# A change to a kernel

A Trainium2 kernel in Tile. Each change is traced through the code before it is run; then its result is given, and at the end why.

## The inputs

From the reference program:

~~~python
D_MODEL = 1024
BATCH = 1
SEQ = 1024
DEPTH = 1
GRID_W = 64
CTX_LEN = 256
D_MIX = D_MODEL
HEAD_DIM = 64
RW_W = D_MIX // 4
RW_H = RW_W // HEAD_DIM
RW_DH = HEAD_DIM
RW_LW = 64
RW_LA = 64
RW_LG = 128
NA_W = D_MIX // 2
NA_H = NA_W // HEAD_DIM
NA_KR = 8
NA_KC = 16
SC_W = D_MIX - RW_W - NA_W
SC_K = 3
PEER_H = 8
PEER_NKEYS = 128
PEER_N = PEER_NKEYS * PEER_NKEYS
PEER_DQ = 256
PEER_TOPK = 16
PEER_CHUNK = 128
NORM_EPS = 1e-6
GN_EPS = 64e-5
NEG_INF = -1e30
IN_SPLITS = (RW_W, RW_W, RW_W, 2 * RW_LW, 2 * RW_LA, RW_LG, NA_W, NA_W, NA_W, SC_W, SC_W, SC_W)
D_IN = sum(IN_SPLITS)
kernel_name = 'hybrid_rwkv7_natten_shortconv_peer_dit'
_drawn_inputs = setup_inputs
def setup_inputs(seed: int = 0) -> dict:
    key = jax.random.key(seed)
    keys = iter(jax.random.split(key, 32))
    nrm = lambda shape, std: std * jax.random.normal(next(keys), shape, jnp.float32)
    L, D = DEPTH, D_MODEL
    return {
        'x': nrm((BATCH, SEQ, D), 1.0),
        'c': nrm((BATCH, D), 1.0),
        'ctx': nrm((BATCH, CTX_LEN, D), 1.0),
        'c_ctx': nrm((D,), 1.0),
        'ada_w': nrm((L, D, 6 * D), 0.5 * D ** -0.5),
        'ada_b': nrm((L, 6 * D), 0.02),
        'norm1_g': 1.0 + nrm((L, D), 0.02),
        'norm2_g': 1.0 + nrm((L, D), 0.02),
        'w_in': nrm((L, D, D_IN), D ** -0.5),
        'rw_w0': jnp.linspace(-5.0, 1.0, RW_W, dtype=jnp.float32) + nrm((L, 2, RW_W), 0.1),
        'rw_w_up': nrm((L, 2, RW_LW, RW_W), 0.5 * RW_LW ** -0.5),
        'rw_a0': nrm((L, 2, RW_W), 0.1),
        'rw_a_up': nrm((L, 2, RW_LA, RW_W), 0.5 * RW_LA ** -0.5),
        'rw_g_up': nrm((L, RW_LG, RW_W), RW_LG ** -0.5),
        'rw_k_k': 0.85 + nrm((L, RW_W), 0.05),
        'rw_k_a': 1.0 + nrm((L, RW_W), 0.05),
        'rw_r_k': nrm((L, RW_H, RW_DH), 0.1),
        'rw_lnx_g': 1.0 + nrm((L, RW_W), 0.02),
        'na_rpb': nrm((L, NA_H, 2 * NA_KR - 1, 2 * NA_KC - 1), 0.1),
        'sc_conv_w': nrm((L, SC_K, SC_W), SC_K ** -0.5),
        'w_out': nrm((L, D_MIX, D), D_MIX ** -0.5),
        'peer_q_w': nrm((L, D, PEER_H * PEER_DQ), D ** -0.5),
        'peer_sub_keys': nrm((L, PEER_H, 2, PEER_NKEYS, PEER_DQ // 2), (PEER_DQ // 2) ** -0.5),
        'peer_u': nrm((L, PEER_N, D), D ** -0.5),
        'peer_v': nrm((L, PEER_N, D), PEER_TOPK ** -0.5),
        'final_g': 1.0 + nrm((D,), 0.02),
    }
def setup_inputs(seed=0):
    import zlib
    import numpy as np
    out = dict(_drawn_inputs(seed))
    spreads = {}
    factors = {'ctx': 2.719,
     'ada_b': 2.822,
     'norm1_g': 6.633,
     'norm2_g': 64.0,
     'rw_w_up': 64.0,
     'rw_a0': 64.0,
     'rw_a_up': 14.946,
     'rw_k_k': 64.0,
     'rw_k_a': 64.0,
     'rw_lnx_g': 64.0,
     'na_rpb': 64.0,
     'final_g': 7.633,
     'c_ctx': 3.387,
     'rw_w0': 8.0,
     'peer_q_w': 3.221,
     'peer_sub_keys': 3.247,
     'peer_u': 3.934,
     'peer_v': 3.206}
    for name, (base, spread) in spreads.items():
        noise = np.random.default_rng([zlib.crc32(name.encode()), seed]).standard_normal(out[name].shape)
        drawn = base * np.exp(spread * noise) if base else spread * noise
        out[name] = jnp.asarray(drawn.astype(out[name].dtype))
    for name, factor in factors.items():
        out[name] = (out[name] * factor).astype(out[name].dtype)
    return out
~~~

## The kernel

This version passes the check below. Parts that the changes do not touch are left out, as marked.

~~~python
# ... lines 1 to 3 stand in the diff
import concourse.tile as tile
from concourse import mybir
from concourse._compat import with_exitstack
F32 = mybir.dt.float32
F32R = mybir.dt.float32r
BF16 = mybir.dt.bfloat16
I32 = mybir.dt.int32
U32 = mybir.dt.uint32
AF = mybir.ActivationFunctionType
OP = mybir.AluOpType
AX = mybir.AxisListType
P = 128
D = 1024
KD = D // P
TC = 256
TL = 1024
T = TC + TL
TBLK = ((0, 256), (256, 512), (768, 512))
LBLK = ((256, 512), (768, 512))
NCH = T // 64
E05 = float(np.exp(np.float32(-0.5)))
(C_ID, C_ONE, C_BD) = range(3)
(C_S0, C_I0, C_S1, C_I1, C_L16, C_L32, C_STK, C_M16, C_X0, C_X1) = range(10)
NCST = 13
# ... lines 28 to 37 stand in the diff
    dbg = dbg or {}
    def tap(name, ap):
        if name in dbg:
            nc.sync.dma_start(dbg[name], ap)
    def pool(name, bufs=1, side="left"):
        return tc.tile_pool(name=name, bufs=bufs, side=side, reuse_waits="tile")
    def ppool(name):
        return tc.tile_pool(name=name, bufs=1, space=bass.MemoryType.PSUM, reuse_waits="tile")
    const = ctx.enter_context(pool("const"))
    dram = ctx.enter_context(tc.tile_pool(name="dram", bufs=1, space=bass.MemoryType.DRAM))
# ... lines 48 to 51 left out
    d_k = dram.tile([P, 2, T], F32, name="d_k")
    d_kk = dram.tile([P, 2, T], F32, name="d_kk")
    d_r = dram.tile([P, 2, TL], F32, name="d_r")
    d_lw = dram.tile([P, T], F32, name="d_lw")
    d_la = dram.tile([P, T], F32, name="d_la")
    d_gt = dram.tile([P, 2, TL], F32, name="d_gt")
    d_v = dram.tile([T, 256], F32, name="d_v")
    d_q = dram.tile([P, 4, TL], F32, name="d_q")
    d_kn = dram.tile([P, 4, T], F32, name="d_kn")
    d_vn = dram.tile([T, 512], F32, name="d_vn")
    d_y = dram.tile([P, KD, TL], F32, name="d_y")
    d_ys = dram.tile([P, 2, 16, 64], F32, name="d_ys")
    d_x1 = dram.tile([TL, D], F32, name="d_x1")
    d_h2 = dram.tile([NG, D], F32, name="d_h2")
    d_u = dram.tile([P, 2, TL], F32, name="d_u")
    d_zb = dram.tile([P, 2, TL], F32, name="d_zb")
    d_h = dram.tile([P, KD, T], F32, name="d_h")
    d_sc = dram.tile([8, P, 16, P], F32, name="d_sc")
    d_ge = dram.tile([P * P, TD], F32, name="d_ge")
    d_g = dram.tile([P * P, TD], F32, name="d_g")
    st_w = ExitStack()
    wst = st_w.enter_context(pool("wst", 2, "right"))
# ... lines 74 to 81 stand in the diff
    n1g = cload("n1g", [P, KD], A["norm1_g"])
    xts = []
    for t0, n in TBLK:
        xts.append(sq.tile([P, KD, n], F32, name=f"xt{t0}", bufs=1))
    nc.sync.dma_start(xts[0], A["xT"][:, :, 0:TC])
    modT = const.tile([P, 48, 2], F32, name="modT")
# ... lines 88 to 95 left out
    def rsqrt(pl, dst, ms, n, eps, scale, tag, get=None):
        get = get or (lambda nm: pl.tile([P, n], F32, tag=nm, name=nm, bufs=1))
# ... lines 98 to 101 left out
        nc.vector.scalar_tensor_tensor(t, ms, eps / scale, t, op0=OP.add, op1=OP.mult)
        nc.vector.scalar_tensor_tensor(t, t, -0.5 * scale, y, op0=OP.mult, op1=OP.mult)
        nc.vector.scalar_tensor_tensor(dst, y, 1.5, t, op0=OP.mult, op1=OP.add)
# ... lines 105 to 111 left out
    nc.vector.tensor_scalar(scc, scc, 0.5, 0.5, op0=OP.mult, op1=OP.add)
    nc.vector.tensor_mul(scc, scc, cc)
    st_p = ExitStack()
    pw1 = st_p.enter_context(ppool("pw1"))
    NBANK = {"ra": 2, "rb": 2, "ch": 1, "pj": 3}
# ... lines 117 to 119 left out
    NWB = 2
    def new_h(blk, i):
        for nm in ("hbh", "hbl"):
            HB[nm] = [wst.tile([P, 512], F32R, tag=f"{nm}{k}", name=f"{nm}{k}_{blk[0]}{i}", bufs=1) for k in range(KD)]
    def split_h(k, x_, n):
        h1 = HB["hbh"][k][:, :n]
        nc.scalar.copy(h1, x_)
        nc.gpsimd.tensor_tensor(HB["hbl"][k][:, :n], x_, h1.bitcast(F32), op=OP.subtract)
    def load_h(t0, n, i):
        new_h((t0, n), i)
        for k2 in range(KD // 2):
            hf = wst.tile([P, 2, 512], F32, tag="w", name=f"hf{k2}_{t0}{i}", bufs=NWB)[:, :, :n]
# ... lines 132 to 134 left out
    def load_w(m):
        w = wst.tile([P, KD, P], F32, tag="w", name=f"w{m}", bufs=NWB)
        nc.sync.dma_start(w, A["w_in"][:, m])
        return w
    def split_w(w, name):
        wh = wst.tile([P, KD, P], F32R, tag="wh", name=f"wh{name}", bufs=2)
        nc.scalar.copy(wh, w)
        wl = wst.tile([P, KD, P], F32R, tag="wl", name=f"wl{name}", bufs=2)
        nc.gpsimd.tensor_tensor(wl, w, wh.bitcast(F32), op=OP.subtract)
        return wh, wl
    def sumsq(b):
        n = TBLK[b][1]
        ps = bank(f"ss{b}", "pj")[:, :n]
        for k in range(KD):
            x2 = sq.tile([P, 512], F32, tag="x2", name=f"x2_{b}{k}", bufs=3)[:, :n]
# ... lines 150 to 156 stand in the diff
        return c_
    def ada_rows(pl, m, scbs, bufs):
        w = pl.tile([P, 2, D], F32, tag="awT", name=f"awT{m}", bufs=bufs)
        i = m if m < 8 else m - 8
        nc.sync.dma_start(w, A["ada_wT"][i:i + 2].rearrange("a p d -> p a d"))
        for a in range(2):
            for j, scb in enumerate(scbs):
# ... lines 164 to 170 stand in the diff
        ps = bank(f"ada{m}", "ra")
        for j in range(2):
            for k in range(KD):
                nc.tensor.matmul(ps[:, 2 * j:2 * j + 2], w[:, j, k, :], scc[:, k, :],
                                 start=k == 0, stop=k == KD - 1)
        nc.vector.tensor_add(modT[:, m:m + 2, :], ps[:, :4].rearrange("p (a b) -> p a b", a=2),
                             ab[:, m:m + 2].unsqueeze(2).to_broadcast([P, 2, 2]))
        ada_rows(sq, m - 8, scbs, 4)
    nc.vector.tensor_add(modT[:, 0:8, :], modT[:, 0:8, :], ab[:, 0:8].unsqueeze(2).to_broadcast([P, 8, 2]))
    sc1 = const.tile([P, KD, 2], F32, name="sc1")
    nc.vector.scalar_tensor_tensor(sc1, modT[:, 8:16, :], 1.0,
                                   n1g.unsqueeze(2).to_broadcast([P, KD, 2]), op0=OP.add, op1=OP.mult)
    def normed(b):
        (t0, n), j, x_ = TBLK[b], int(b == 0), xts[b]
        r_ = sq.tile([P, n], F32, name=f"rst{b}", bufs=1)
        rsqrt(sq, r_, ss[b], n, 1e-6, 1.0 / D, f"rn{n}")
        for k in range(KD):
            nc.vector.tensor_mul(x_[:, k, :], x_[:, k, :], r_)
            nc.scalar.activation(x_[:, k, :], x_[:, k, :], AF.Identity, bias=modT[:, k, j:j + 1], scale=sc1[:, k, j:j + 1])
# ... lines 190 to 195 left out
    for b in (1, 2):
        nc.sync.dma_start(xts[b], A["xT"][:, :, TBLK[b][0]:TBLK[b][0] + 512])
        ss.append(sumsq(b))
    n2g = cload("n2g", [P, KD], A["norm2_g"])
    w0t = cload("w0t", [P, 4], A["rw_w0"])
    a0t = cload("a0t", [P, 4], A["rw_a0"])
    kkt = cload("kkt", [P, 2], A["rw_k_k"])
    kat = cload("kat", [P, 2], A["rw_k_a"])
    rkt = cload("rkt", [P, 2], A["rw_r_k"])
    lnx = cload("lnx", [P, 2, 64], A["rw_lnx_g"])
    cvw = cload("cvw", [P, 2, 3], A["sc_conv_w"])
    gup = cload("gup", [P, 256], A["rw_g_up"])
# ... lines 208 to 210 left out
    st_n.close()
    def proj(m, blk, evac):
        wh, wl = split_w(wpre.pop(0) if wpre else load_w(m), m)
        t0, n = blk
        ps = bank(f"pj{m}_{t0}", "pj")
# ... lines 216 to 218 left out
    def stg(name):
        return wst.tile([P, 512], F32, tag="stg", name=name, bufs=4)
    def spill(dst, off=0, func=None, scale=1.0):
        def f(ps, t0, n):
# ... lines 223 to 227 left out
            nc.scalar.dma_start(dst[:, t0 - off:t0 - off + n], s)
        return f
    def spill_tok(dst, c0):
        def f(ps, t0, n):
            s = stg(f"st{t0}")[:, :n]
            nc.scalar.copy(s, ps)
            pt = bank(f"ptk{c0}{t0}", "pj")
# ... lines 235 to 237 left out
            nc.scalar.copy(s2, pt[:, :n])
            nc.scalar.dma_start(dst[t0:t0 + n, c0:c0 + P].rearrange("(j p) c -> p j c", p=P),
                              s2.rearrange("p (j c) -> p j c", c=P))
        return f
    def kev(h):
        def f(ps, t0, n):
            s = stg(f"ks{h}{t0}")[:, :n]
            nc.scalar.copy(s, ps)
# ... lines 246 to 248 left out
            pn = bank(f"kn{h}{t0}", "pj")
            nc.tensor.matmul(pn[:, :n], onbd, s2, start=True, stop=True)
            rs = stg(f"kr{h}{t0}")[:, :n]
            rsqrt(wst, rs, pn[:, :n], n, 1e-12, 1.0, f"kn{n}", stg)
            nc.vector.scalar_tensor_tensor(rs, s, kkt[:, h:h + 1], rs, op0=OP.mult, op1=OP.mult)
            nc.sync.dma_start(d_kk[:, h, t0:t0 + n], rs)
        return f
    def gev(ps, t0, n):
        s = stg(f"sg{t0}")
        nc.scalar.activation(s, ps, AF.Tanh, scale=0.5)
        nc.vector.tensor_scalar(s, s, 0.5, 0.5, op0=OP.mult, op1=OP.add)
        for h in range(2):
            pg = bank(f"pg{h}{t0}", "pj")
            nc.tensor.matmul(pg, gup[:, h * P:(h + 1) * P], s, start=True, stop=True)
            s2 = stg(f"gt{h}{t0}")
            nc.scalar.copy(s2, pg)
            nc.scalar.dma_start(d_gt[:, h, t0 - TC:t0 - TC + n], s2)
    def rwkv_inputs(blk):
        proj(6, blk, spill(d_lw, func=AF.Tanh))
        proj(7, blk, spill(d_la))
        for h in range(2):
            proj(2 + h, blk, kev(h))
            proj(4 + h, blk, spill_tok(d_v, h * P))
        if blk[0]:
# ... lines 273 to 283 stand in the diff
                zc = stg(f"zc{i}{blk[0]}")
                proj(23 + i, blk, lambda ps, t0, n, zc=zc: nc.scalar.copy(zc, ps))
                def uev(ps, t0, n, i=i, zc=zc):
                    nc.vector.tensor_mul(zc, ps, zc)
                    nc.sync.dma_start(d_u[:, i, t0 - TC:t0 - TC + n], zc)
                proj(25 + i, blk, uev)
                proj(21 + i, blk, spill(d_zb[:, i, :], TC))
    rwkv_inputs(TBLK[0])
    st_c = ExitStack()
    cw = st_c.enter_context(pool("cw"))
    cst = cw.tile([P, NCST - 3, P], F32, name="cst")
    nc.sync.dma_start(cst, A["cst"][:, 3:, :])
# ... lines 296 to 299 left out
    nc.sync.dma_start(wup, A["rw_w_up"])
    nc.sync.dma_start(aup, A["rw_a_up"])
# ... lines 302 to 314 left out
    st_g = ExitStack()
    gp = st_g.enter_context(pool("gp"))
# ... lines 317 to 330 left out
    def b2(ap):
# ... lines 332 to 335 left out
    def batch(step, d):
        g = 0 if step == 0 else (step if d == 0 else 5 - step)
        c0, t0, lat = 4 * g, 256 * g, g > 0
# ... lines 339 to 350 left out
        for h in range(2):
            ci = 2 * d + h
            def gt(name, shape, bufs=1, h=h):
                return gp.tile(shape, F32, tag=name, name=f"{name}_{step}{d}{h}", bufs=bufs)
# ... lines 355 to 365 left out
            if last:
                rb = rot("kx", [P, 4, P], 1)
                bps = bank(f"bo{g}{h}", "ra")
                for a in range(2):
                    q_ = slice(64 * a, 64 * a + 64)
                    nc.vector.scalar_tensor_tensor(rb[q_, :, q_], v4(rc)[q_], rkt[q_, h:h + 1], kr_[q_], op0=OP.mult, op1=OP.mult)
                for u in range(4):
                    nc.tensor.matmul(bps[:, 2 * u:2 * u + 2], rb[:, u, :], ones[:, 0:2], start=True, stop=True)
                nc.vector.tensor_mul(bon[:, h], vS, bps[:, 0:8:2].unsqueeze(2).to_broadcast([P, 4, 64]))
            pw = bank(f"wr{step}{ci}", "ra")
            nc.tensor.matmul(pw[:, :256], wup[:, ci, :], lwt[:, 0, :], start=True, stop=True)
            nc.tensor.matmul(pw[:, 256:], aup[:, ci, :], lwt[:, 1, :], start=True, stop=True)
            th, q, at = gt("th", [P, 256]), gt("q", [P, 256]), gt("at", [P, 256])
            x2, x4 = gt("x2", [P, 256]), gt("x4", [P, 256])
            first = nc.scalar.activation(th, pw[:, :256], AF.Tanh, bias=hb[:, ci:ci + 1], scale=0.5)
            for _ in range(2 if step else 0):
                zs = P * TD // 32
# ... lines 383 to 388 left out
            nc.vector.tensor_scalar(th, th, -0.25 * E05, -0.25 * E05, op0=OP.mult, op1=OP.add)
# ... lines 390 to 394 left out
            nc.vector.scalar_tensor_tensor(x2, x2, 1.0, x4, op0=OP.add, op1=OP.mult)
            nc.vector.scalar_tensor_tensor(x2, th, 1.0, x2, op0=OP.add, op1=OP.mult)
            nc.scalar.activation(th, q, AF.Square, bias=1.0)
            nc.scalar.activation(x4, q, AF.Square, bias=1.0, scale=-1.0)
            de, di = gt("de", [P, 4, 65]), gt("di", [P, 4, 65])
# ... lines 400 to 402 left out
            nc.vector.tensor_scalar(at, at, 0.5, 0.5, op0=OP.mult, op1=OP.add)
            at = v4(at)
            pe, pi = gt("pe", [P, 4, 65]), gt("pi", [P, 4, 65])
            sl = slice(None, None, 1 if d == 0 else -1)
            fl = lambda t_: t_.rearrange("p c t -> p (c t)")[:, sl]
            nc.vector.tensor_tensor_scan(fl(pe), fl(de), d1, 0.0, OP.mult, OP.add)
            nc.vector.tensor_tensor_scan(fl(pi), fl(di), d1, 0.0, OP.mult, OP.add)
            inc, exc, inv = pe[:, :, 1 - d:65 - d], pe[:, :, d:64 + d], pi[:, :, 1 - d:65 - d]
            tot = pe[:, :, 64:65] if d == 0 else pe[:, :, 0:1]
            nb, kd = v4(gt("x2", [P, 256])), v4(gt("x4", [P, 256]))
# ... lines 413 to 419 stand in the diff
            nc.gpsimd.tensor_mul(krd[:, :, 0, :], stk4, tot.to_broadcast([P, 4, 64]))
            bb, kb, kx = (rot(n_, [P, 4, P], 1) for n_ in ("bb", "kb", "kx"))
            for a in range(2):
                ps_, cs_ = slice(64 * a, 64 * a + 64), slice(64 * a, 64 * a + 64)
                nc.gpsimd.tensor_mul(bb[ps_, :, cs_], nb[ps_], inv[ps_])
                nc.gpsimd.tensor_mul(kb[ps_, :, cs_], kd[ps_], inv[ps_])
                nc.scalar.copy(kx[ps_, :, cs_], krd[ps_, :, 2, :])
            totb = tot.to_broadcast([P, 4, P])
            bh, kh = gt("bh", [P, 4, P], 2), gt("bh", [P, 4, P], 2)
            nc.gpsimd.tensor_mul(bh, bb, totb)
            nc.gpsimd.tensor_mul(kh, kb, totb)
            p1, p2 = bank(f"p1_{step}{ci}", "ra"), bank(f"p2_{step}{ci}", "ra")
            o_ = 0 if lat else 64
            for lhs, pp_ in ((bb, p1), (kb, p2)):
                for u in range(4):
                    r_ = krd[:, u, 1:3, :].rearrange("p a b -> p (a b)")[:, o_:]
# ... lines 436 to 441 left out
            E, lk = gt("E", [P, 4, P], 3), gt("lk", [P, 4, P])
            bn, gk = gt("bn", [P, 4, 256], 4), gt("gk", [P, 4, P], 4)
            def msk(dst, src, m):
                nc.vector.tensor_mul(bdv(dst), src.unsqueeze(2).to_broadcast([P, 4, 2, 64]), m)
            ex = v4(gt("q", [P, 256]))
            nc.vector.tensor_mul(ex, p1v[:, :, 1, :], cst[:, C_X0 if d == 0 else C_X1, 0:64].unsqueeze(1).to_broadcast([P, 4, 64]))
            nc.vector.tensor_reduce(E16[:, 4 * h:4 * h + 4, :], ex.rearrange("p u (b c) -> p u c b", c=16), op=OP.add, axis=AX.X)
# ... lines 449 to 453 left out
            kt = gt("kt", [P, 4, P], 4)
            rx = gt("rx", [P, 4, 192], 3)
            for src, dst in ((kx, rx[:, :, 0:P]), (bh, bn[:, :, 0:P]), (kh, kt)):
                ps = bank(f"tr_{step}{ci}", "ra")
                for u in range(4):
                    nc.tensor.transpose(ps[:, u * P:(u + 1) * P], src[:, u, :], ident)
                nc.scalar.copy(dst, ps.rearrange("p (c b) -> p c b", c=4))
            ps = bank(f"lkv_{step}{ci}", "ra")
            for u in range(4):
                nc.tensor.matmul(ps[:, u * 64:(u + 1) * 64], lk[:, u, :], vS[:, u, :], start=True, stop=True)
            nc.scalar.copy(rx[:, :, P:], ps[:, :256].rearrange("p (c b) -> p c b", c=4))
            S[h] = dict(E=E, bn=bn, gk=gk, kt=kt, rx=rx, krd=krd, vS=vS, gt=gt)
# ... lines 466 to 472 left out
        for h in range(2):
            s, ci = S[h], 2 * d + h
            gt = s["gt"]
# ... lines 476 to 556 left out
        if not last:
            nc.scalar.copy(y, src)
# ... lines 559 to 564 left out
        if "ysum" in dbg:
            nc.sync.dma_start(dbg["ysum"][:, :, c0 - 4:c0, :], y)
        st_ = gp.tile([P, 4, 8], F32, tag="st", name=f"st{g}", bufs=1)
        mu, va, rs = st_[:, 0, :], st_[:, 1, :], st_[:, 2, :]
        nc.vector.tensor_reduce(mu.rearrange("p (h c) -> p h c", h=2), y, op=OP.add, axis=AX.X)
# ... lines 570 to 574 left out
        nc.vector.tensor_reduce(va, y2, op=OP.add, axis=AX.X)
# ... lines 576 to 578 left out
        for h in range(2):
# ... lines 580 to 583 left out
            ps = bank(f"yo{h}{g}", "rb")
# ... lines 585 to 587 left out
        nc.sync.dma_start(d_y[:, 0:2, tl:tl + 256], gs)
# ... lines 589 to 593 left out
    load_h(*TBLK[2], 0)
    rwkv_inputs(TBLK[2])
    batch(1, 1)
    for step in range(2, 5):
        for d in range(2):
# ... lines 599 to 610 stand in the diff
            nc.vector.memset(u[:, 0:1], 0.0)
            nc.vector.memset(u[:, TL + 1:TL + 2], 0.0)
            nc.sync.dma_start(u[:, 1:TL + 1], d_u[:, i, :])
            nc.sync.dma_start(zb, d_zb[:, i, :])
            s_ = cvp.tile([P, TL], F32, tag="cs", name=f"cs{i}")
            nc.vector.tensor_scalar_mul(s_, u[:, 0:TL], cvw[:, i, 0:1])
            for j in (1, 2):
# ... lines 618 to 653 stand in the diff
            for i, qb in enumerate(qbs):
# ... lines 655 to 668 stand in the diff
                pw = bank(f"pw{hd}{qb}", tags[0])
                nc.tensor.matmul(pw[:, :n1], q_, kh[:, kw:kw + n1], start=True, stop=False)
                nc.tensor.matmul(pw[:, :n1], q_, kl[:, kw:kw + n1], start=False, stop=True)
                pc = bank(f"pc{hd}{qb}", tags[0])
                for c0, kc in ((0, 0), (256, kw + n1)):
                    nc.tensor.matmul(pc[:, c0:c0 + 256], q_, kh[:, kc:kc + 256], start=True, stop=False)
                    nc.tensor.matmul(pc[:, c0:c0 + 256], q_, kl[:, kc:kc + 256], start=False, stop=True)
                nc.vector.tensor_tensor_reduce(s[:, 256:256 + n1], pw[:, :n1], bi[:, :n1], 1.0, NEG, OP.add, OP.max, m2[:, 0:1])
                nc.vector.tensor_reduce(m2[:, 1:2], pc[:, :256], op=OP.max, axis=AX.X)
                nc.vector.tensor_tensor_reduce(s[:, 256 + n1:nt], pc[:, 256:], bi[:, n1:], 1.0, m2[:, 0:1], OP.add, OP.max, m2[:, 2:3])
                nc.vector.tensor_scalar(m2[:, 3:4], m2[:, 1:2], m2[:, 2:3], -1.0, op0=OP.max, op1=OP.mult)
                nc.scalar.activation(s[:, 0:256], pc[:, :256], AF.Exp, bias=m2[:, 3:4], accum_out=m2[:, 4:5])
                nc.scalar.activation(s[:, 256:nt], s[:, 256:nt], AF.Exp, bias=m2[:, 3:4], accum_out=m2[:, 5:6])
# ... lines 682 to 688 stand in the diff
                    for j in range(jn):
                        nc.tensor.transpose(ps[:, j * P:(j + 1) * P], s[:, (j0 + j) * P:(j0 + j + 1) * P], ident)
                    dst = pT[:, j0:j0 + jn, :].rearrange("p a b -> p (a b)")
                    if j0 == 0:
                        nc.scalar.copy(dst, ps[:, :jn * P])
                    else:
# ... lines 695 to 701 stand in the diff
        for i, qb in enumerate(qbs):
            ps = bank(f"yt{qb}", tags[1])
            for f in range(4):
                nc.tensor.transpose(ps[:, f * P:(f + 1) * P], yns[i][:, f * P:(f + 1) * P], ident)
            yt = na.tile([P, 4, P], F32, tag="yt", name=f"yt{qb}", bufs=1)
# ... lines 707 to 712 stand in the diff
        nt = n // P
        def split_w2(src, name):
            w = tp_.tile([P, KD, P], F32, tag="w", name=f"v{name}", bufs=2)
            nc.sync.dma_start(w, src)
            wh = tp_.tile([P, KD, P], F32R, tag="wh", name=f"vh{name}", bufs=2)
            nc.scalar.copy(wh, w)
            wl = tp_.tile([P, KD, P], F32R, tag="wl", name=f"vl{name}", bufs=2)
            nc.gpsimd.tensor_tensor(wl, w, wh.bitcast(F32), op=OP.subtract)
            return wh, wl
        ah = tp_.tile([P, KD, 384], F32R, tag="ah", name=f"ah{gi}")[:, :, :n]
        al = tp_.tile([P, KD, 384], F32R, tag="al", name=f"al{gi}")[:, :, :n]
        x1 = tp_.tile([P, KD, 384], F32, tag="x1", name=f"x1_{gi}")[:, :, :n]
        for k in range(KD):
            nc.sync.dma_start(x1[:, k, :], A["xT"][:, k, TC + f0:TC + f0 + n])
            yk = tp_.tile([P, 384], F32, tag="yk", name=f"yk{gi}{k}", bufs=2)[:, :n]
            nc.sync.dma_start(yk, d_y[:, k, f0:f0 + n])
            nc.scalar.copy(ah[:, k, :], yk)
            nc.vector.tensor_tensor(al[:, k, :], yk, ah[:, k, :].bitcast(F32), op=OP.subtract)
        for m in range(KD):
            wh, wl = split_w2(A["w_out"][:, m], f"o{gi}{m}")
            ps = bank(f"o{gi}{m}", "rb")[:, :n]
            for k in range(KD):
# ... lines 735 to 741 stand in the diff
                    for j in range(4):
                        nc.tensor.transpose(ps[:, j * P:(j + 1) * P], x1[:, q * 4 + j, tt * P:(tt + 1) * P], ident)
                    xr = tp_.tile([P, 512], F32, tag="xr", name=f"xr{gi}{tt}{q}", bufs=2)
                    nc.scalar.copy(xr, ps)
                    nc.scalar.dma_start(dst[t0 + tt * P:t0 + (tt + 1) * P, q * 512:(q + 1) * 512], xr)
        pq = bank(f"s2{gi}", "ra")[:, :n]
        for k in range(KD):
# ... lines 749 to 760 stand in the diff
            nc.vector.tensor_mul(x1[:, k, :], x1[:, k, :], r2)
# ... lines 762 to 769 stand in the diff
            for k in range(KD):
                mm3(ps, (wh[:, k, :], wl[:, k, :]), (ah[:, k, :], al[:, k, :]), k == 0, k == KD - 1)
            keys = tp_.tile([P, P], F32, tag="keys", name=f"keys{gi}{hp2}", bufs=2)
            nc.sync.dma_start(keys, A["keysT"][hp2])
            qh = tp_.tile([P, 384], F32, tag="qh", name=f"qh{gi}{hp2}", bufs=2)[:, :n]
            nc.scalar.copy(qh, ps)
            ps = bank(f"sc{gi}{hp2}", "ra")
            for tt in range(nt):
                nc.tensor.matmul(ps[:, tt * P:(tt + 1) * P], qh[:, tt * P:(tt + 1) * P], keys, start=True, stop=True)
            so = tp_.tile([P, 384], F32, tag="so", name=f"so{gi}{hp2}", bufs=2)[:, :n]
            nc.scalar.copy(so, ps[:, :n])
            nc.scalar.dma_start(d_sc[f0 // P:f0 // P + nt, :, hp2, :].rearrange("t p n -> p t n"),
                                so.rearrange("p (t n) -> p t n", n=P))
            yield
    def topk(tt):
        sct = tk.tile([P, 16, P], F32, tag="sc", name=f"sc{tt}", bufs=2)
        nc.sync.dma_start(sct, d_sc[tt])
        tv = tk.tile([P, 16, 16], F32, tag="tv", name=f"tv{tt}")
        ti = tk.tile([P, 16, 16], U32, tag="ti", name=f"ti{tt}")
        for hp2 in range(16):
# ... lines 790 to 795 left out
            yield
        tf = tk.tile([P, 8, 2, 16], BF16, tag="tf", name=f"tf{tt}")
        nc.scalar.copy(tf.rearrange("p a b c -> p (a b c)"), ti.rearrange("p a b -> p (a b)"))
        tvv = tv.rearrange("p (h s) n -> p h s n", s=2)
        a_, b_ = tvv[:, :, 0, :], tvv[:, :, 1, :]
        cand = tk.tile([P, 8, 50], F32, tag="cand", name=f"cand{tt}")
        cpos = 0
        for i0, i1 in ((0, 1), (1, 2), (2, 3), (3, 4), (4, 5), (5, 8), (8, 16)):
            ni, nj = i1 - i0, 16 // (i0 + 1) if i0 < 8 else 1
            dst = cand[:, :, cpos:cpos + ni * nj].rearrange("p h (i j) -> p h i j", j=nj)
            nc.vector.tensor_add(dst, a_[:, :, i0:i1].unsqueeze(3).to_broadcast([P, 8, ni, nj]),
                                 b_[:, :, 0:nj].unsqueeze(2).to_broadcast([P, 8, ni, nj]))
            cpos += ni * nj
        ts_ = tk.tile([P, 8, 16], F32, tag="ts", name=f"ts{tt}")
        tpx = tk.tile([P, 8, 16], U32, tag="tpx", name=f"tpx{tt}")
# ... lines 811 to 825 left out
        for s0, w_ in zip(starts[1:], widths[1:]):
            e_ = tk.tile([P, P], BF16, tag="e_", name=f"e{tt}{s0}", bufs=2)
            nc.vector.tensor_scalar(e_, pf, float(s0), None, op0=OP.is_ge)
            nc.vector.scalar_tensor_tensor(pb[:, 1, :], e_, -float(w_), pb[:, 1, :], op0=OP.mult, op1=OP.add)
            nc.vector.tensor_add(pb[:, 0, :], pb[:, 0, :], e_)
        yield
        ij = tk.tile([P, 2, 8, 16], F32, tag="ij", name=f"ij{tt}")
        for s in range(2):
            eq = tk.tile([P, P, 16], BF16, tag="eq", name=f"eq{tt}{s}")
            nc.vector.tensor_tensor(eq, pb[:, s, :].unsqueeze(2).to_broadcast([P, P, 16]),
                                    iota.unsqueeze(1).to_broadcast([P, P, 16]), op=OP.is_equal)
            e4 = eq.rearrange("p (h k) n -> p h k n", h=8)
            nc.vector.tensor_mul(e4, e4, tf[:, :, s, :].unsqueeze(2).to_broadcast([P, 8, 16, 16]))
            nc.vector.tensor_reduce(ij[:, s], e4, op=OP.add, axis=AX.X)
            yield
        i_, j_ = (ij[:, s].rearrange("p a b -> p (a b)") for s in range(2))
        if tt < GT:
            nc.vector.scalar_tensor_tensor(idx[:, tt, :], i_, 128.0, j_, op0=OP.mult, op1=OP.add)
        else:
            nc.vector.scalar_tensor_tensor(i_, i_, 128.0, j_, op0=OP.mult, op1=OP.add)
            nc.vector.tensor_scalar(idx[:, tt, :], i_, float(TD), tcol[:, tt:tt + 1], op0=OP.mult, op1=OP.add)
        g_ = gate[:, tt, :].rearrange("p (a b) -> p a b", a=8)
        nc.vector.tensor_sub(g_, ts_, ts_[:, :, 0:1].to_broadcast([P, 8, 16]))
        nc.scalar.activation(g_, g_, AF.Exp)
        gs = tk.tile([P, 8], F32, tag="gs", name=f"gs{tt}")
        nc.vector.tensor_reduce(gs, g_, op=OP.add, axis=AX.X)
# ... lines 852 to 855 left out
    def scatter(tt):
        prev, mine = zfill, []
        for h in range(8):
            cur = []
            for s in range(16 * h, 16 * h + 16):
                st = nc.gpsimd.indirect_dma_start(out=gflat, out_offset=bass.IndirectOffsetOnAxis(ap=idx[:, tt, s:s + 1], axis=0),
                                                  in_=gate[:, tt, s:s + 1], in_offset=None, compute_op=OP.add)
# ... lines 863 to 869 left out
                yield
            prev = cur
            mine += cur
        scats.extend(mine)
        last_scat.extend(prev)
# ... lines 875 to 891 stand in the diff
    ex = st_i.enter_context(pool("ex"))
    g2b = ex.tile([P, D], F32, name="g2b")
    for q in range(2):
        ps = bank(f"g2{q}", "pj")
        for j in range(4):
            k = q * 4 + j
            dg = ex.tile([P, P], F32, tag="dg", name=f"dgx{k}")
            nc.vector.tensor_scalar_mul(dg, ident, modT[:, 40 + k, 0:1])
            nc.tensor.matmul(ps[:, j * P:(j + 1) * P], ones, dg, start=True, stop=True)
        nc.scalar.copy(g2b[:, q * 512:(q + 1) * 512], ps)
    UVB, AHEAD = 7, 4
    def finish(tt, acc):
        x1r = ex.tile([P, D], F32, tag="uv", name=f"x1r_{tt}", bufs=UVB)
        nc.sync.dma_start(x1r, d_x1[tt * P:(tt + 1) * P, :])
        fg = ex.tile([P, D], F32, tag="uv", name=f"fg{tt}", bufs=UVB)
        nc.sync.dma_start(fg, A["final_g"])
# ... lines 908 to 911 left out
        rsqrt(ex, sm[:, 1:2], sm[:, 0:1], 1, 1e-6, 1.0 / D, "fn")
        nc.vector.scalar_tensor_tensor(acc, acc, sm[:, 1:2], fg, op0=OP.mult, op1=OP.mult)
        nc.sync.dma_start(out[tt * P:(tt + 1) * P, :], acc)
    def rows(tab, tt, use):
        q = []
        for s in range(P):
            r = ex.tile([P, D], F32, tag="uv", name=f"r{tab[5:]}{tt}_{s}", bufs=UVB)
            nc.gpsimd.indirect_dma_start(out=r, out_offset=None, in_=A[tab],
                                         in_offset=bass.IndirectOffsetOnAxis(ap=idx[:, tt, s:s + 1], axis=0))
# ... lines 921 to 923 left out
            yield
        for i in range(AHEAD):
            use(P - AHEAD + i, q.pop(0))
    def gathered():
        for tt in range(GT):
            h2 = ex.tile([P, D], F32, tag="h2", name=f"h2_{tt}")
            nc.sync.dma_start(h2, d_h2[tt * P:(tt + 1) * P, :])
            act = ex.tile([P, P], F32, tag="act", name=f"act{tt}", bufs=2)
            yield from rows("peer_u", tt, lambda s, u: nc.vector.tensor_tensor_reduce(
                u, u, h2, 1.0, 0.0, OP.mult, OP.add, act[:, s:s + 1]))
            w = ex.tile([P, P], F32, tag="gw", name=f"gw{tt}", bufs=2)
            nc.scalar.activation(w, act, AF.Gelu_apprx_tanh)
            nc.vector.tensor_mul(w, w, gate[:, tt, :])
            acc = ex.tile([P, D], F32, tag="acc", name=f"acc{tt}")
            def add(s, v):
                if s == 0:
                    nc.vector.tensor_scalar_mul(acc, v, w[:, 0:1])
                else:
                    nc.vector.scalar_tensor_tensor(acc, v, w[:, s:s + 1], acc, op0=OP.mult, op1=OP.add)
            yield from rows("peer_v", tt, add)
# ... lines 944 to 946 left out
    def advance(n):
        while done[0] < n:
            done[0] += 1
            next(gat, None)
    def split(pl, src, shape, tag, name, bufs):
        w = pl.tile(shape, F32, tag=tag, name=name, bufs=2)
        nc.sync.dma_start(w, src)
        wh = pl.tile(shape, F32R, tag=tag + "h", name=name + "h", bufs=bufs)
        nc.scalar.copy(wh, w)
# ... lines 956 to 1005 stand in the diff
            ps = bank(f"ds{e}_{t0}", "pj")[:, :n]
            for k in range(KD):
                mm3(ps, (uh[:, k, :], ul[:, k, :]), (h2h[:, k, t0:t0 + n], h2l[:, k, t0:t0 + n]), k == 0, k == KD - 1)
            nc.scalar.activation(ge[:, t0:t0 + n], ps, AF.Gelu_apprx_tanh)
        nc.scalar.dma_start(d_ge[e * P:(e + 1) * P, :], ge)
    drain(sca)
    drain(srt)
    st_u.close()
    st_b.close()
    st_k.close()
    dn = st_i.enter_context(pool("dn", 1, "right"))
    dacc = dn.tile([P, TD // P, D], F32, name="dacc")
    NGRP = P // EB
    for g in range(NGRP):
        ws, vs = [], []
        for j in range(EB):
            e = g * EB + j
            wt = dn.tile([P, TD], F32, tag="dw", name=f"dw{e}", bufs=2)
            nc.sync.dma_start(wt, d_ge[e * P:(e + 1) * P, :])
            gt_ = dn.tile([P, TD], F32, tag="dg", name=f"dgt{e}", bufs=1)
            ld = nc.sync.dma_start(gt_, d_g[e * P:(e + 1) * P, :])
            for c in last_scat:
                tc.add_manual_dep(ld.ins, c.ins.name, SYNC, reason="all gates in place")
            nc.vector.tensor_mul(wt, wt, gt_)
            wh = dn.tile([P, TD], F32R, tag="dwh", name=f"dwh{e}", bufs=EB + 1)
            nc.scalar.copy(wh, wt)
            wl = dn.tile([P, TD], F32R, tag="dwl", name=f"dwl{e}", bufs=EB + 1)
# ... lines 1033 to 1039 stand in the diff
                c_ = slice(tt * P, (tt + 1) * P)
                d_ = slice(q * 512, (q + 1) * 512)
                for j in range(EB):
                    mm3(ps, (ws[j][0][:, c_], ws[j][1][:, c_]), (vs[j][0][:, d_], vs[j][1][:, d_]), j == 0, j == EB - 1)
                if g == 0:
                    nc.scalar.copy(dacc[:, tt, d_], ps)
                else:
                    nc.vector.tensor_add(dacc[:, tt, d_], ps, dacc[:, tt, d_])
    advance(10 ** 6)
    for tt in range(TD // P):
        finish(GT + tt, dacc[:, tt, :])
    st_i.close()
    st_p.close()
def layout(inputs):
# ... lines 1054 to 1056 left out
    fm = lambda a: c(a.reshape(-1, P).T)
    o["xT"] = c(np.concatenate([f["ctx"][0], f["x"][0]], 0).T.reshape(KD, P, T).transpose(1, 0, 2))
    o["c_rows"] = c(np.broadcast_to(np.stack([f["c"][0], f["c_ctx"]]), (P, 2, D)))
# ... lines 1060 to 1062 left out
    o["ada_w"] = blk(w[:, D:2 * D])
    o["ada_wT"] = c(np.concatenate([w[:, :D], w[:, 2 * D:]], 1).T.reshape(40, P, D))
# ... lines 1065 to 1068 left out
    o["rw_w0"] = c(f["rw_w0"][0].reshape(4, P).T)
    o["rw_a0"] = c(f["rw_a0"][0].reshape(4, P).T)
# ... lines 1071 to 1080 left out
    o["sc_conv_w"] = c(f["sc_conv_w"][0].T.reshape(2, P, 3).transpose(1, 0, 2))
# ... lines 1082 to 1107 left out
    for c_, t_ in tri.items():
        k[:, 3 + c_] = same & t_
    for c_, b_ in ((C_L16, 16), (C_L32, 32)):
# ... lines 1111 to 1115 left out
    for c_, t_ in ((C_X0, (i % 64) < j), (C_X1, (i % 64) > j)):
# ... lines 1117 to 1132 left out
~~~

## The check

Each version is built for the chip and then run in the instruction-level simulator with its race detector on. The run must end, and the outputs must be finite and agree with the reference within bounds. A version can fail by a data race, a semaphore race, a deadlock, NaN or inf, wrong values, a read of memory that it has not written, or a refusal by the build. The simulator fills memory that was never written with NaN and refuses most reads of bytes that still belong to an earlier tile. Tile gives a tile its slot at its first write; tiles of one tag take their slots in the order in which the code first writes them, while other ready work may be reordered; a deadlock over slots is found when the kernel is built.

## Change 1, to the kernel above

~~~diff
--- before.py
+++ after.py
@@ -1,3 +1,4 @@
+import itertools
 from contextlib import ExitStack
 import numpy as np
 import concourse.bass as bass
@@ -28,10 +29,10 @@
 GT = 3
 NG = GT * P
 TD = TL - NG
-GROUPS = ((0, 384), (384, 256), (640, 384))
+GROUPS = ((0, 256), (256, 384), (640, 384))
 DBLK = ((0, 256), (256, 384))
 EB = 8
-N_NA, N_G1, N_G2, N_U = 110, 40, 50, 130
+PACE = dict(b1=60, g1=50, b2=40, g2=40, u=300)
 @with_exitstack
 def hybrid_kernel(ctx: ExitStack, tc: tile.TileContext, A: dict, out: bass.AP, dbg=None):
     nc = tc.nc
@@ -74,8 +75,10 @@
     st_n = ExitStack()
     sq = st_n.enter_context(pool("sq", 2, "right"))
     cc = cload("cc", [P, KD, 2], A["cc"])
-    crow = sq.tile([P, 2, D], F32, name="crow", bufs=1)
-    nc.sync.dma_start(crow, A["c_rows"])
+    crl = wst.tile([P, D], F32, name="crl", bufs=1)
+    crc = sq.tile([P, D], F32, name="crc", bufs=1)
+    nc.sync.dma_start(crl, A["c_rows"][:, 0, :])
+    nc.sync.dma_start(crc, A["c_rows"][:, 1, :])
     cst2 = cload("cst2", [P, 3, P], A["cst"][:, 0:3, :])
     ident, ones, onbd = cst2[:, 0, :], cst2[:, 1, :], cst2[:, 2, :]
     ab = cload("ab", [P, 48], A["ada_b"])
@@ -150,7 +153,7 @@
             nc.scalar.activation(x2, xts[b][:, k, :], AF.Square)
             nc.tensor.matmul(ps, ones, x2, start=k == 0, stop=k == KD - 1)
         return ps
-    def silu_rows(pl, c_, t):
+    def silu_rows(c_, t):
         nc.scalar.activation(t, c_, AF.Tanh, scale=0.5)
         nc.vector.tensor_scalar(t, t, 0.5, 0.5, op0=OP.mult, op1=OP.add)
         nc.vector.tensor_mul(c_, c_, t)
@@ -164,7 +167,7 @@
                 o_ = pl.tile([P, D], F32, tag="awo", name=f"awo{m}{a}{j}", bufs=2) if j + 1 < len(scbs) else w[:, a, :]
                 nc.vector.tensor_tensor_reduce(o_, w[:, a, :], scb, 1.0, 0.0, OP.mult, OP.add, modT[:, m + a, j:j + 1])
     ss = [sumsq(0)]
-    scbs = [silu_rows(sq, crow[:, j, :], sq.tile([P, D], F32, tag="awo", name=f"ct{j}", bufs=2)) for j in range(2)]
+    scbs = [silu_rows(c_, sq.tile([P, D], F32, tag="awo", name=f"ct{j}", bufs=2)) for j, c_ in enumerate((crl, crc))]
     for m in range(8, 16, 2):
         w = sq.tile([P, 2, KD, P], F32, tag="aw", name=f"aw{m}", bufs=4)
         nc.sync.dma_start(w, A["ada_w"][:, m - 8:m - 6])
@@ -273,11 +276,18 @@
             for h in range(2):
                 proj(h, blk, spill(d_r[:, h, :], TC))
             proj(8, blk, gev)
+    def more_ada(n):
+        for m in itertools.islice(left, n):
+            w = wst.tile([P, D], F32, tag="w", name=f"awT{m}", bufs=NWB)
+            nc.sync.dma_start(w, A["ada_wT"][m - 8])
+            nc.vector.tensor_tensor_reduce(w, w, crl, 1.0, 0.0, OP.mult, OP.add, modT[:, m, 0:1])
     def other_inputs(blk):
         for i in range(4):
+            more_ada(2)
             proj(13 + i, blk, spill(d_kn[:, i, :]))
             proj(17 + i, blk, spill_tok(d_vn, i * P))
             if blk[0]:
+                more_ada(2)
                 proj(9 + i, blk, spill(d_q[:, i, :], TC, scale=0.125))
         if blk[0]:
             for i in range(2):
@@ -413,7 +423,7 @@
             nc.vector.scalar_tensor_tensor(nb, kk, -1.0, at, op0=OP.mult, op1=OP.mult)
             nc.vector.tensor_scalar(kd, at, -1.0, kat[:, h:h + 1], op0=OP.add, op1=OP.mult)
             nc.vector.scalar_tensor_tensor(kd, kd, 1.0, kr_, op0=OP.add, op1=OP.mult)
-            krd = gt("krd", [P, 4, 3, 64], 4)
+            krd = gt("krd", [P, 4, 3, 64], 3)
             nc.vector.tensor_mul(krd[:, :, 2, :], kk, exc)
             if lat:
                 nc.vector.tensor_mul(krd[:, :, 1, :], v4(rc), inc)
@@ -599,12 +609,15 @@
             batch(step, d)
     st_g.close()
     st_c.close()
+    left = iter(range(16, 48))
     other_inputs(TBLK[2])
     load_h(*TBLK[1], 1)
     other_inputs(TBLK[1])
     load_h(*TBLK[0], 1)
     other_inputs(TBLK[0])
+    more_ada(32)
     st_w.close()
+    nc.vector.tensor_add(modT[:, 16:, 0], modT[:, 16:, 0], ab[:, 16:])
     with pool("cvp", 1, "right") as cvp:
         for i in range(2):
             u, zb = cvp.tile([P, TL + 2], F32, tag="cu", name=f"cu{i}"), cvp.tile([P, TL], F32, tag="cz", name=f"cz{i}")
@@ -618,36 +631,27 @@
                 nc.vector.scalar_tensor_tensor(s_, u[:, j:j + TL], cvw[:, i, j:j + 1], s_, op0=OP.mult, op1=OP.add)
             nc.vector.tensor_mul(s_, zb, s_)
             nc.sync.dma_start(d_y[:, 6 + i, :], s_)
-    st_k = ExitStack()
-    tk = st_k.enter_context(pool("tk", 1, "right"))
-    st_i = ExitStack()
-    ip = st_i.enter_context(pool("ip"))
-    idx = ip.tile([P, 8, P], I32, name="idx")
-    gate = ip.tile([P, 8, P], F32, name="gate")
-    sc2 = ip.tile([P, KD], F32, name="sc2")
-    tcol = ip.tile([P, 8], F32, name="tcol")
-    nc.gpsimd.iota(tcol, pattern=[[P, 8]], base=-NG, channel_multiplier=1, allow_small_or_imprecise_dtypes=True)
-    iota = ip.tile([P, 16], BF16, name="iota")
-    nc.gpsimd.iota(iota, pattern=[[1, 16]], base=0, channel_multiplier=0, allow_small_or_imprecise_dtypes=True)
-    def attend(na, qbs, w0, w1, tags):
+    def attend(na, qbs, w0, w1, tags, nbuf):
         q0, nq, nk = qbs[0] * P, len(qbs) * P, TC + w1 - w0
-        vN = na.tile([P, 10, 512], F32, name=f"vN{q0}", bufs=1)
-        nc.sync.dma_start(vN, d_vn.rearrange("(j p) c -> p j c", p=P))
+        vN = na.tile([P, nk // P, 512], F32, name=f"vN{q0}", bufs=1)
+        nc.sync.dma_start(vN[:, :2], d_vn[:TC].rearrange("(j p) c -> p j c", p=P))
+        nc.sync.dma_start(vN[:, 2:], d_vn[TC + w0:TC + w1].rearrange("(j p) c -> p j c", p=P))
         yns = [na.tile([P, 512], F32, tag=f"yn{i}", name=f"yn{qb}", bufs=1) for i, qb in enumerate(qbs)]
+        ns = TC + (640 if any(4 <= 2 * qb <= 10 for qb in qbs) else 512)
         for hd in range(8):
             f, half = divmod(hd, 2)
             hs = slice(64 * half, 64 * half + 64)
-            kd = na.tile([P, T], F32, tag="kd", name=f"kd{hd}{q0}", bufs=1)[:, :nk]
-            kh = na.tile([P, T], F32R, tag="kh", name=f"kh{hd}{q0}")[:, :nk]
-            qd = na.tile([P, 640], F32, tag="qd", name=f"qd{hd}{q0}")[:, :nq]
-            qs = na.tile([P, 640], F32R, tag="qs", name=f"qs{hd}{q0}")[:, :nq]
+            kd = na.tile([P, nk], F32, tag="kd", name=f"kd{hd}{q0}", bufs=1)
+            kh = na.tile([P, nk], F32R, tag="kh", name=f"kh{hd}{q0}")
+            qd = na.tile([P, nq], F32, tag="qd", name=f"qd{hd}{q0}")
+            qs = na.tile([P, nq], F32R, tag="qs", name=f"qs{hd}{q0}")
             for a in range(2):
                 ds = slice(64 * a, 64 * a + 64)
                 nc.sync.dma_start(kd[ds, :TC], d_kn[hs, f, 0:TC])
                 nc.sync.dma_start(kd[ds, TC:], d_kn[hs, f, TC + w0:TC + w1])
                 nc.sync.dma_start(qd[ds], d_q[hs, f, q0:q0 + nq])
             nc.scalar.copy(kh, kd)
-            kl = na.tile([P, T], F32R, tag="kl", name=f"kl{hd}{q0}")[:, :nk]
+            kl = na.tile([P, nk], F32R, tag="kl", name=f"kl{hd}{q0}")
             nc.gpsimd.tensor_tensor(kl, kd, kh.bitcast(F32), op=OP.subtract)
             nc.scalar.copy(qs, qd)
             nc.vector.tensor_tensor(qs[64:], qd[64:], qs[64:].bitcast(F32), op=OP.subtract)
@@ -655,14 +659,14 @@
                 r = 2 * qb
                 inner = 4 <= r <= 10
                 k0, nw = ((r - 4) * 64, 640) if inner else ((0, 512) if r < 4 else (512, 512))
-                bi = na.tile([P, 640], F32, tag="bi", name=f"bi{hd}{qb}", bufs=3)[:, :nw]
+                bi = na.tile([P, ns - TC], F32, tag="bi", name=f"bi{hd}{qb}", bufs=nbuf[2])[:, :nw]
                 if inner:
                     nc.sync.dma_start(bi, A["rpbm"][hd].rearrange("p a b -> p (a b)"))
                 else:
                     m0 = k0 // 64 - r + 7
                     nc.sync.dma_start(bi, A["rpb"][hd].rearrange("p a b -> p (a b)")[:, m0 * 64:m0 * 64 + nw])
                 q_ = qs[:, i * P:(i + 1) * P]
-                s = na.tile([P, 896], F32, tag="s", name=f"s{hd}{qb}", bufs=4)
+                s = na.tile([P, ns], F32, tag="s", name=f"s{hd}{qb}", bufs=nbuf[0])
                 m2 = na.tile([P, 8], F32, tag="m2", name=f"m2{hd}{qb}", bufs=3)
                 n1, kw = nw - 256, TC + k0 - w0
                 nt = 256 + nw
@@ -682,7 +686,7 @@
                 nc.vector.tensor_add(m2[:, 6:7], m2[:, 4:5], m2[:, 5:6])
                 nc.vector.reciprocal(m2[:, 7:8], m2[:, 6:7])
                 nb_ = nt // P
-                pT = na.tile([P, 7, P], F32, tag="pT", name=f"pT{hd}{qb}", bufs=3)
+                pT = na.tile([P, ns // P, P], F32, tag="pT", name=f"pT{hd}{qb}", bufs=nbuf[1])
                 for j0 in range(0, nb_, 4):
                     jn = min(4, nb_ - j0)
                     ps = bank(f"pt{hd}{qb}{j0}", tags[1])
@@ -695,7 +699,7 @@
                         nc.vector.tensor_copy(dst, ps[:, :jn * P])
                 po = bank(f"po{hd}{qb}", tags[2])
                 for j in range(nb_):
-                    vt_ = j if j < 2 else 2 + k0 // P + (j - 2)
+                    vt_ = j if j < 2 else j + (k0 - w0) // P
                     nc.tensor.matmul(po[:, :64], pT[:, j, :], vN[:, vt_, hd * 64:(hd + 1) * 64], start=j == 0, stop=j == nb_ - 1)
                 nc.vector.tensor_scalar_mul(yns[i][:, hd * 64:(hd + 1) * 64], po[:, :64], m2[:, 7:8])
                 yield
@@ -707,6 +711,21 @@
             nc.scalar.copy(yt, ps.rearrange("p (f b) -> p f b", f=4))
             nc.scalar.dma_start(d_y[:, 2:6, qb * P:(qb + 1) * P], yt)
     NEG = -3.0e38
+    with pool("na", 2, "right") as na:
+        for _ in attend(na, range(0, 2), 0, 512, ("pj", "pj", "pj"), (2, 2, 2)):
+            pass
+    st_k = ExitStack()
+    tk = st_k.enter_context(pool("tk", 1, "right"))
+    st_i = ExitStack()
+    ip = st_i.enter_context(pool("ip"))
+    idx = ip.tile([P, 8, P], I32, name="idx")
+    gate = ip.tile([P, 8, P], F32, name="gate")
+    sc2 = ip.tile([P, KD], F32, name="sc2")
+    nc.vector.scalar_tensor_tensor(sc2, modT[:, 32:40, 0], 1.0, n2g, op0=OP.add, op1=OP.mult)
+    tcol = ip.tile([P, 8], F32, name="tcol")
+    nc.gpsimd.iota(tcol, pattern=[[P, 8]], base=-NG, channel_multiplier=1, allow_small_or_imprecise_dtypes=True)
+    iota = ip.tile([P, 16], BF16, name="iota")
+    nc.gpsimd.iota(iota, pattern=[[1, 16]], base=0, channel_multiplier=0, allow_small_or_imprecise_dtypes=True)
     hd_ = {}
     def group(gi, tp_):
         f0, n = GROUPS[gi]
@@ -735,7 +754,7 @@
                 mm3(ps, (wh[:, k, :], wl[:, k, :]), (ah[:, k, :], al[:, k, :]), k == 0, k == KD - 1)
             nc.vector.scalar_tensor_tensor(x1[:, m, :], ps, modT[:, 16 + m, 0:1], x1[:, m, :], op0=OP.mult, op1=OP.add)
             yield
-        def to_rows(dst, t0):
+        def to_rows(dst, t0, nt):
             for tt in range(nt):
                 for q in range(2):
                     ps = bank(f"xt{gi}{tt}{q}", "ra")
@@ -749,12 +768,12 @@
             x2 = tp_.tile([P, 384], F32, tag="yk", name=f"x2n{gi}{k}", bufs=2)[:, :n]
             nc.scalar.activation(x2, x1[:, k, :], AF.Square)
             nc.tensor.matmul(pq, ones, x2, start=k == 0, stop=k == KD - 1)
-        to_rows(d_x1, f0)
+        to_rows(d_x1, f0, nt)
         r2 = tp_.tile([P, 384], F32, tag="r2", name=f"r2{gi}")[:, :n]
         rsqrt(tp_, r2, pq, n, 1e-6, 1.0 / D, f"rn2{n}" if n == 384 else "rn2s")
-        if gi == 0:
-            ah = tp_.tile([P, KD, 384], F32R, tag="ah", name=f"hh{gi}")
-            al = tp_.tile([P, KD, 384], F32R, tag="al", name=f"hl{gi}")
+        if f0 < NG:
+            ah = tp_.tile([P, KD, 384], F32R, tag="ah", name=f"hh{gi}")[:, :, :n]
+            al = tp_.tile([P, KD, 384], F32R, tag="al", name=f"hl{gi}")[:, :, :n]
         else:
             ah, al = (t[:, :, f0 - NG:f0 - NG + n] for t in hd_["h2"])
         for k in range(KD):
@@ -762,8 +781,11 @@
             nc.scalar.activation(x1[:, k, :], x1[:, k, :], AF.Identity, bias=modT[:, 24 + k, 0:1], scale=sc2[:, k:k + 1])
             nc.vector.tensor_copy(ah[:, k, :], x1[:, k, :])
             nc.gpsimd.tensor_tensor(al[:, k, :], x1[:, k, :], ah[:, k, :].bitcast(F32), op=OP.subtract)
-        if gi == 0:
-            to_rows(d_h2, 0)
+            if f0 < NG < f0 + n:
+                nc.scalar.copy(hd_["h2"][0][:, k, :f0 + n - NG], ah[:, k, NG - f0:].bitcast(F32))
+                nc.scalar.copy(hd_["h2"][1][:, k, :f0 + n - NG], al[:, k, NG - f0:].bitcast(F32))
+        if f0 < NG:
+            to_rows(d_h2, f0, (min(NG, f0 + n) - f0) // P)
         for hp2 in range(16):
             wh, wl = split_w2(A["q_w"][:, hp2], f"q{gi}{hp2}")
             ps = bank(f"q{gi}{hp2}", "rb")[:, :n]
@@ -875,17 +897,6 @@
     def drain(gen):
         for _ in gen:
             pass
-    with pool("na", 2, "right") as na, pool("mp") as mp:
-        crl, ctl = (mp.tile([P, D], F32, name=n_) for n_ in ("crl", "ctl"))
-        nc.sync.dma_start(crl, A["c_rows"][:, 0, :])
-        silu_rows(mp, crl, ctl)
-        left = iter(range(16, 48, 2))
-        for _ in attend(na, range(0, 3), 0, 640, ("pj", "ra", "rb")):
-            m = next(left, None)
-            if m:
-                ada_rows(mp, m, [crl], 2)
-    nc.vector.tensor_add(modT[:, 16:, 0], modT[:, 16:, 0], ab[:, 16:])
-    nc.vector.scalar_tensor_tensor(sc2, modT[:, 32:40, 0], 1.0, n2g, op0=OP.add, op1=OP.mult)
     st_a = ExitStack()
     drain(group(0, st_a.enter_context(pool("tp"))))
     st_a.close()
@@ -956,50 +967,58 @@
         wl = pl.tile(shape, F32R, tag=tag + "l", name=name + "l", bufs=bufs)
         nc.vector.tensor_tensor(wl, w, wh.bitcast(F32), op=OP.subtract)
         return wh, wl
-    st_na = ExitStack()
-    na = st_na.enter_context(pool("nb", 2, "right"))
-    drain(topk(0))
-    for i, _ in enumerate(attend(na, range(3, 8), 128, 1024, ("pj", "ra", "rb"))):
-        advance((i + 1) * N_NA // 40)
-    st_na.close()
-    if "yT" in dbg:
-        nc.sync.dma_start(dbg["yT"], d_y)
-    st_b = ExitStack()
-    hb2 = st_b.enter_context(pool("hb2", 1, "right"))
-    hd_["h2"] = [hb2.tile([P, KD, TD], F32R, name=n_) for n_ in ("h2h", "h2l")]
-    h2h, h2l = hd_["h2"]
-    st_a = ExitStack()
-    tp2 = st_a.enter_context(pool("tp2"))
-    for i, _ in enumerate(group(1, tp2)):
-        advance(N_NA + (i + 1) * N_G1 // 24)
-    tks = {3: topk(3)}
-    for i, _ in enumerate(group(2, tp2)):
-        advance(N_NA + N_G1 + (i + 1) * N_G2 // 24)
-        next(tks[3], None)
-        next(tks[3], None)
-    drain(tks[3])
-    st_a.close()
-    n0 = N_NA + N_G1 + N_G2
     def sorts():
-        for tt in (4, 1, 5, 6, 7, 2):
+        for tt in (0, 3, 4, 1, 5, 6, 7, 2):
             yield from topk(tt)
             sorted_.append(tt)
+            yield
     def chain():
         for tt in range(GT, 8):
             while tt not in sorted_:
                 next(srt)
             yield from scatter(tt)
-    sorted_, sdone = [0, 3], [0]
-    srt, sca = sorts(), chain()
+    sorted_, srt, sca = [], sorts(), chain()
+    gbase, sdone = [0], [0]
+    def beside(gen, n, ng, ns=0, nsort=0, upto=None):
+        g0, s0 = gbase[0], sdone[0]
+        for i, _ in enumerate(gen):
+            advance(g0 + (i + 1) * ng // n)
+            for _ in range(nsort):
+                if upto not in sorted_:
+                    next(srt)
+            while sdone[0] < s0 + (i + 1) * ns // n:
+                sdone[0] += 1
+                next(sca, None)
+        while upto is not None and upto not in sorted_:
+            next(srt)
+        gbase[0] = g0 + ng
+    while 0 not in sorted_:
+        next(srt)
+    tagsb = ("pj", "ra", "rb")
+    with pool("nb1", 2, "right") as na:
+        beside(attend(na, range(2, 5), 0, 896, tagsb, (4, 3, 3)), 24, PACE["b1"])
+    st_b = ExitStack()
+    hb2 = st_b.enter_context(pool("hb2", 1, "right"))
+    hd_["h2"] = [hb2.tile([P, KD, TD], F32R, name=n_) for n_ in ("h2h", "h2l")]
+    h2h, h2l = hd_["h2"]
+    with pool("tp1") as tp2:
+        beside(group(1, tp2), 24, PACE["g1"])
+    with pool("nb2", 2, "right") as na:
+        beside(attend(na, range(5, 8), 384, 1024, tagsb, (4, 3, 3)), 24, PACE["b2"], 60, 3, 3)
+    with pool("tp2") as tp2:
+        beside(group(2, tp2), 24, PACE["g2"], 120, 2, 4)
+    if "yT" in dbg:
+        nc.sync.dma_start(dbg["yT"], d_y)
+    n0, s0 = gbase[0], sdone[0]
     st_u = ExitStack()
     du = st_u.enter_context(pool("du"))
     for e in range(P):
-        while sdone[0] < (e + 1) * (TD + 32) // P:
+        while sdone[0] < s0 + (e + 1) * (TD - s0 + 24) // P:
             sdone[0] += 1
             next(sca, None)
         for _ in range(2):
             next(srt, None)
-        advance(n0 + (e + 1) * N_U // P)
+        advance(n0 + (e + 1) * PACE["u"] // P)
         uh, ul = split(du, A["peer_ut"][e], [P, KD, P], "u", f"du{e}", 3)
         ge = du.tile([P, TD], F32, tag="ge", name=f"ge{e}", bufs=3)
         for t0, n in DBLK:
@@ -1033,7 +1052,7 @@
             nc.vector.tensor_tensor(wl, wt, wh.bitcast(F32), op=OP.subtract)
             ws.append((wh, wl))
             vs.append(split(dn, A["peer_v"][e * P:(e + 1) * P, :], [P, D], "v", f"dv{e}", EB + 1))
-            advance(n0 + N_U + (e + 1) * (GT * 2 * P - n0 - N_U) // 120)
+            advance(n0 + PACE["u"] + (e + 1) * (GT * 2 * P - n0 - PACE["u"]) // 120)
         for tt in range(TD // P):
             for q in range(2):
                 ps = bank(f"dp{g}{tt}{q}", ("ra", "rb")[q])
~~~

### Trace

1. Hunks in order.
- `GROUPS` becomes (0,256),(256,384),(640,384); `PACE` replaces the `N_*` constants.
- `crow` splits into `crl` in `wst` and `crc` in `sq`, and `silu_rows` loses its pool argument.
- `more_ada` computes modT columns 16 to 47 inside `other_inputs` with tag "w".
- `krd` goes from 4 bufs to 3.
- `attend` gets exact shapes, a partial `vN`, a new `vt_` and `nbuf`. It is called for blocks 0-1, 2-4 and 5-7.
- `ip`, `tk` and `sc2` open after the first attend.
- `group` copies part of h2 into `hd_["h2"]`; `to_rows` takes `nt`.
- `sorts`, `chain` and `beside` reorder gathers, sorts and scatters.

2. Are the `crl` bytes written and alive at each use? `nc.sync.dma_start(crl, A["c_rows"][:, 0, :])` loads it and `silu_rows(c_, ...)` overwrites it in place. `wst` closes at `st_w.close()`, after the final `more_ada(32)`. The `sq` tile `crc` is read only by `silu_rows` and by `ada_rows` for modT columns 0..7, before `st_n.close()`. Both lifetimes are covered.

3. Does `more_ada` fill every column? `left` is bound before the first call of `other_inputs`. TBLK[2] runs i=0..3 with 2+2 each: m=16..31. TBLK[1] gives m=32..47. TBLK[0] and `more_ada(32)` find the iterator empty. The index m-8 runs 8..39 inside 40 rows, as the old `i = m - 8` did. The tile is [P,1024] fp32, 4096 B, equal to the other "w" tiles. The reduce writes `modT[:, m, 0:1]`; w and crl both start at partition 0, so the Trainium skill's quadrant rule for two SBUF inputs is met. The bias add follows `st_w.close()`, and `sc2` is written after that, ahead of `group(0)`.

4. Can "w" with two slots lock? `wpre` is popped first by `rwkv_inputs(TBLK[0])`, long before `left` exists. Each `more_ada` tile ends in its own reduce, so a later load waits only on earlier work.

5. `krd` with 3 slots: a batch keeps h=0 and h=1 alive. Batch n uses slots 0 and 1, and batch n+1 h=0 uses slot 2. Batch n+1 h=1 waits for batch n h=0, whose readers precede it. No cycle. Space in that phase: +4096 for `crl`, -3072 for `krd`, net +1024 B. The total cannot be formed from printed lines, so this remains a small risk.

6. First attend: w0=0, w1=512, nk=768, vN has 6 blocks. `vN[:, 2:]` takes d_vn rows 256..768, 4 blocks. No qb is inner, so ns=768. At qb=1: r=2, k0=0, nw=512, n1=256, kw=256. pw reads kh 256:512 and pc reads 512:768. pT has 6 blocks and nb_=6. With all tags "pj" (3 banks), pw, pc and the first pt fill them; the second pt waits for pw's vector read, and po waits for pc's Exp. Both waits point backward, so they are satisfiable.

7. Second attend: w1=896, nk=1152, 9 blocks, ns=896. qb=2: k0=0. qb=4: r=8, k0=256, kw=512, n1=384, pc reads 896:1152, exactly nk. `vt_` = j+2, at most 8. In range.

8. Third attend: w0=384, nk=896, 7 blocks. qb=5: r=10 is inner, k0=384, kw=256, `vt_`=j. qb=6: k0=512, kw=384, pc reads 640:896, and `vt_`=j+1: block 3 holds tokens 512..639, which is right. m0=3, columns 192:704. qb=7: m0=1. The indices agree with the layout.

9. d_y against groups. Group 0 needs columns 0..255 (qb 0,1), group 1 needs 256..639 (qb 2,3,4), group 2 the rest. Each attend is emitted before its group, so no read precedes its write.

10. Group 1: `f0 < NG < f0 + n` is 256<384<640. The copies take ah[:, k, 128:384] into h2 columns 0:256, and group 2 fills 256:640 of TD=640. The copied values are already rounded and the ScalarE output is F32R. `to_rows(d_h2, 256, 1)` writes rows 256..383; group 0 writes 0..255 with nt=2. `hd_["h2"]` is created before group 1 and unused in group 0. All columns are present.

11. Does a sort read `d_sc` before its group writes it? Group 0 writes tiles 0,1; group 1 writes 2,3,4; group 2 writes 5,6,7. The order is 0,3,4,1,5,6,7,2. `while 0 not in sorted_` stops at the new `yield` directly after the append, so topk(3) does not begin early. b1 and g1 have ns=0 and no sort. b2 sorts only up to 3 and g2 only up to 4. The chain could still force more: one scatter tile takes 128 yields; b2 reaches sdone=60 and g2 reaches 180, inside tile 4 (129..256). Tile 5 is not demanded until the u loop, after group 2. This ordering holds.

12. Do gathers outrun idx or d_h2? One tt takes 256 advances. Counts: 60, 110, 150, 190. tt=1 starts at 257, near e+1=29 of the u loop, after 58 sort steps. The printed yields of topk come to about 19 plus one; hidden lines may add some, but 58 leaves wide room. tt=2 needs more than 512; u ends at 490, and `drain(srt)` comes before `dn`. Row block 2 of d_h2 dates from group 1.

13. Scatter end: at e=127 the bound is 180+(640-180+24)=664, above 640, and `drain(sca)` follows. Loads of d_g hold manual dependencies on `last_scat`. Lines 863 to 869 are left out, but the head chain still starts from `zfill`, issued in the batches before any scatter.

14. Space of `nb2` beside `hb2`. Previously `tp2` stood there: w/wh/wl 24, ah/al/x1 36, yk 3, r2 1.5, rsqrt 5, xr 4, keys 1, qh 3, so 3, about 80.5 KiB. `nb2`: vN 14, yn 6, kd 3.5, kh 7, kl 7, qd 3, qs 3, bi 7.5, s 14, pT 10.5, yt 2, m2 under 0.4, about 77.9 KiB. It is no larger than what fitted with the same neighbours. `nb1` is about 87 KiB without `hb2`, against about 99 for the old `nb`.

15. Stack order: right holds tk, then nb1 (closed), hb2, nb2 (closed). Left holds ip, ex, then tp1, tp2 and du in turn. Closures are last-in first-out. Each `beside` count of 24 matches 8*3 or 8+16 yields.

16. Weighing. No fault was found. The riskiest new access is topk reading `d_sc` under the interleaved schedule, closed by the `yield` after `sorted_.append(tt)` and the `upto` tests. The remaining doubt is the 1 KiB growth beside `gp`, and hidden dependency lines. The forecast is a pass.

Verdict before the run: it passes the check (chance of passing: 82 in 100).

### Result

The version passed the check.

## Why change 1 passed

A near version produced NaN or inf:

~~~text
NonfiniteError: d_sc_77 has 262144 nan elements, 100%
~~~

From that version to this one:

~~~diff
--- before.py
+++ after.py
@@ -972,4 +972,5 @@
             yield from topk(tt)
             sorted_.append(tt)
+            yield
     def chain():
         for tt in range(GT, 8):
~~~

The weakest place is the first loop, `while 0 not in sorted_:` with `next(srt)`, which runs before group 1. `topk(tt)` issues its load of `d_sc[tt]` before its first `yield`, and the order is now 0, 3, 4, 1, 5, 6, 7, 2.

Without the bare `yield` after `sorted_.append(tt)`, the `next` that ends `topk(0)` also enters `topk(3)` and emits `nc.sync.dma_start(sct, d_sc[tt])` for tile 3. At that point only group 0, tokens 0 to 255, has written `d_sc`, so tiles 0 and 1 exist. Tile 3 comes from group 1 (tokens 256 to 639). No earlier write exists for Tile to order the load against.

The near version's message fits: 262144 = 128 · 16 · 128 elements, one whole tile of `d_sc`, 100% NaN. The message names `d_sc` but not the tile; tile 3 is read from the code.

With the `yield`, the loop tests `sorted_` before more is emitted, and the `upto` tests hold `b2` to tile 3 and `g2` to tile 4. Both come from group 1. Tile 5 and later wait until after group 2.

The deciding rule comes from the code's generator order; that unwritten memory reads as NaN comes from the stated check.

On a chip. No chip run of this version is shown, and a pass in the simulator leaves that open.

The trace in hindsight. The forecast was right. Step 11 decided it: it found that `topk(3)` would otherwise begin early and named the `yield` that stops it; step 16 ranked this as the riskiest access. The recount of 128 scatter yields per tile, 60 and 180 scatters, 257 at e+1=29, and 664 against 640 agrees.

Steps 4 (`wpre`) and 13 (`zfill`, the dependencies) rested partly on left-out lines. Step 5 could not form its total. The pass settles that the +1024 B fits, and settles the hidden dependencies for the simulator only.

To carry over. When a change makes a lazily advanced generator emit loads earlier or in another order, check what one `next` emits after the last awaited result, up to the following `yield`, and whether each tile it reads already has its writer emitted.
